# A change to a kernel

A Trainium2 kernel in Tile for eight cores. Each change is traced through the code before it is run; then its result is given, and at the end why.

## The inputs

From the reference program:

~~~python
D_MODEL = 1024
BATCH = 1
SEQ = 1024
DEPTH = 1
DEC_BATCH = 1
DEC_SEQ = 256
PAST_LEN = 128
N_FGROUPS = 4
FGROUP_DIM = 64
F_WIDTH = N_FGROUPS * FGROUP_DIM
N_HEADS = 6
QK_NOPE_DIM = 128
QK_ROPE_DIM = 64
V_HEAD_DIM = 128
QK_HEAD_DIM = QK_NOPE_DIM + QK_ROPE_DIM
Q_LORA_RANK = 384
KV_LORA_RANK = 256
ATTN_WIDTH = N_HEADS * V_HEAD_DIM
MIX_WIDTH = F_WIDTH + ATTN_WIDTH
IN_WIDTH = F_WIDTH + Q_LORA_RANK + KV_LORA_RANK + QK_ROPE_DIM
D_FF = ((8 * D_MODEL // 3 + 255) // 256) * 256
ROPE_THETA = 10000.0
EPS = 1e-6
Q_BLOCK = 128
SM_SCALE = 1.0 / math.sqrt(QK_HEAD_DIM)
kernel_name = "fnet_mla_parallel_encoder"
_drawn_inputs = setup_float32
def setup_float32(seed: int = 0) -> dict:
    key = jax.random.key(0)
    ks = jax.random.split(key, 16)
    f32 = jnp.float32
    def w(k, shape, fan_in):
        return jax.random.normal(k, shape, f32) * (fan_in ** -0.5)
    def gain(k, shape):
        return 1.0 + 0.02 * jax.random.normal(k, shape, f32)
    return {
        "x_prompt": jax.random.normal(ks[0], (BATCH, SEQ, D_MODEL), f32),
        "x_sample": jax.random.normal(ks[1], (DEC_BATCH, DEC_SEQ, D_MODEL), f32),
        "norm_mix_g": gain(ks[2], (DEPTH, D_MODEL)),
        "w_in": w(ks[3], (DEPTH, D_MODEL, IN_WIDTH), D_MODEL),
        "q_norm_g": gain(ks[4], (DEPTH, Q_LORA_RANK)),
        "w_q_up": w(ks[5], (DEPTH, Q_LORA_RANK, N_HEADS * QK_HEAD_DIM), Q_LORA_RANK),
        "kv_norm_g": gain(ks[6], (DEPTH, KV_LORA_RANK)),
        "w_kv_up": w(ks[7], (DEPTH, KV_LORA_RANK, N_HEADS * (QK_NOPE_DIM + V_HEAD_DIM)), KV_LORA_RANK),
        "w_out": w(ks[8], (DEPTH, MIX_WIDTH, D_MODEL), MIX_WIDTH),
        "norm_ffn_g": gain(ks[9], (DEPTH, D_MODEL)),
        "w_gate": w(ks[10], (DEPTH, D_MODEL, D_FF), D_MODEL),
        "w_up": w(ks[11], (DEPTH, D_MODEL, D_FF), D_MODEL),
        "w_down": w(ks[12], (DEPTH, D_FF, D_MODEL), D_FF),
        "final_norm_g": gain(ks[13], (D_MODEL,)),
    }
def setup_float32(seed=0):
    import zlib
    import numpy as np
    out = dict(_drawn_inputs(seed))
    spreads = {}
    factors = {'norm_mix_g': 6.766,
     'q_norm_g': 8.0,
     'kv_norm_g': 8.0,
     'norm_ffn_g': 4.049,
     'final_norm_g': 2.742}
    for name, (base, spread) in spreads.items():
        noise = np.random.default_rng([zlib.crc32(name.encode()), seed]).standard_normal(out[name].shape)
        drawn = base * np.exp(spread * noise) if base else spread * noise
        out[name] = __import__('jax').numpy.asarray(drawn.astype(out[name].dtype))
    for name, factor in factors.items():
        out[name] = (out[name] * factor).astype(out[name].dtype)
    return out
def setup_inputs():
    return {k: jnp.asarray(v).astype(jnp.bfloat16) for k, v in setup_float32(0).items()}
~~~

## The kernel

This version passes the check below.

~~~python
import math
from contextlib import ExitStack
import numpy as np
import concourse.libnrt as L
from concourse import bass, mybir
BF = mybir.dt.bfloat16
FH = mybir.dt.float16
F32 = mybir.dt.float32
AF = mybir.ActivationFunctionType
ALU = mybir.AluOpType
AX = mybir.AxisListType
EPS = 1e-6
SCALE = 1.0 / math.sqrt(192.0)
ALL = [list(range(8))]
def input_shard_spec():
    eight = ("core_a", "core_b", "hbm")
    return {
        "x_prompt": (None, eight, None),
        "x_sample": (None, eight, None),
        "w_gate": (None, None, "hbm"),
        "w_up": (None, None, "hbm"),
        "w_down": (None, "hbm", None),
    }
def _tables():
    inv = 1.0 / (10000.0 ** (np.arange(0, 64, 2, dtype=np.float64) / 64.0))
    rope = np.zeros((8, 128, 2, 160), np.float32)
    for r in range(8):
        pos = np.concatenate([r * 128 + np.arange(128), r * 32 + np.arange(32)])
        ang = inv[np.arange(128) % 32][:, None] * pos[None, :]
        rope[r, :, 0] = np.cos(ang)
        sgn = np.where(np.arange(128) % 64 < 32, -1.0, 1.0)[:, None]
        rope[r, :, 1] = np.sin(ang) * sgn
    dp = np.zeros((8, 128, 8, 2, 128), np.float16)
    ds = np.zeros((8, 128, 2, 2, 32), np.float16)
    n = np.arange(8)[None, :] * 128 + np.arange(128)[:, None]
    p = np.arange(128)
    ns = (p // 16 * 32)[:, None] + np.arange(2)[None, :] * 16 + (p % 16)[:, None]
    for r in range(8):
        s = r * 128 + np.arange(128)
        a = 2 * np.pi * ((n[:, :, None] * s) % 1024) / 1024.0
        dp[r, :, :, 0] = np.cos(a) / 32.0
        dp[r, :, :, 1] = np.sin(a) / 32.0
        s = r * 32 + np.arange(32)
        a = 2 * np.pi * ((ns[:, :, None] * s) % 256) / 256.0
        ds[r, :, :, 0] = np.cos(a) / 16.0
        ds[r, :, :, 1] = np.sin(a) / 16.0
    seq = np.concatenate([dp.reshape(8, 128, 2048), ds.reshape(8, 128, 128)], axis=2)
    m = np.arange(64)
    a = 2 * np.pi * ((m[:, None] * m[None, :]) % 64) / 64.0
    cst = np.zeros((128, 3, 128), np.float16)
    cst[:, 0] = np.eye(128)
    for g in range(2):
        cst[g * 64:g * 64 + 64, 1, g * 64:g * 64 + 64] = np.cos(a) / 8.0
        cst[g * 64:g * 64 + 64, 2, g * 64:g * 64 + 64] = -np.sin(a) / 8.0
    return rope.reshape(8 * 128, 320), seq.reshape(8 * 128, 2176), cst.reshape(128, 384)
def kernel(tc, ins, outs):
    nc = tc.nc
    rope_np, seq_np, cst_np = _tables()
    rope_d = nc.inline_tensor(rope_np, name="rope_tab")
    seq_d = nc.inline_tensor(seq_np, name="seq_tab")
    cst_d = nc.inline_tensor(cst_np, name="cst_tab")
    mm = nc.tensor.matmul
    NB = 11
    NA = 6
    def kp(ap):
        return ap.rearrange("(k p) c -> p k c", p=128)
    with ExitStack() as es:
        P = es.enter_context(tc.sbuf_pool(name="cst", bufs=1))
        WK = es.enter_context(tc.sbuf_pool(name="wk", bufs=2))
        PB = es.enter_context(tc.psum_pool(name="psb", bufs=2))
        PS = es.enter_context(tc.psum_pool(name="ps", bufs=4))
        kv_guard = tc.sbuf_pool(name="kv", bufs=1, side="right", reuse_waits="tile")
        KV = kv_guard.__enter__()
        e_guard = tc.sbuf_pool(name="early", bufs=1, side="left", reuse_waits="tile")
        E = e_guard.__enter__()
        def bank(shape):
            t = PS.tile([128, 512], F32, tag="ps", name="ps")
            n = int(np.prod(shape))
            if len(shape) == 1:
                return t[:, 0:n]
            if len(shape) == 2:
                return t[:, 0:n].rearrange("p (a b) -> p a b", b=shape[1])
            return t[:, 0:n].rearrange("p (a b c) -> p a b c", b=shape[1], c=shape[2])
        def big():
            return PB.tile([128, 1024], F32, tag="big", name="big")
        def after(inst, gate, sync=True):
            tc.add_manual_dep(inst.ins, gate.ins.name, mybir.DependencyInfo(
                mybir.DependencyClass.Sync if sync else mybir.DependencyClass.NoSync, mybir.DependencyReason.DATA),
                reason="order of the DMA queue")
        KA = KV.tile([128, 8, 4, 128], FH, name="KA")
        KB = KV.tile([128, 8, 3, 128], FH, name="KB")
        KS = KV.tile([128, 8, 7, 32], FH, name="KS")
        VA = KV.tile([128, 8, 384], FH, name="VA")
        VB = KV.tile([128, 8, 640], FH, name="VB")
        VS = KV.tile([128, 2, 1024], FH, name="VS")
        hall = P.tile([128, 2, 8, 160], FH, name="hall")
        drP = P.tile([128, 1024], BF, name="drP")
        drS = P.tile([128, 256], BF, name="drS")
        goP = P.tile([128, 8, 1024], BF, name="goP")
        goS = P.tile([128, 8, 256], BF, name="goS")
        cc = es.enter_context(tc.collective(
            replica_groups=ALL,
            shared_outs=[KA[:], KB[:], KS[:], VA[:], VB[:], VS[:], hall[:, 1, :, :], drP[:], drS[:], goP[:], goS[:]],
            sems=12))
        sKA, sKB, sKS, sVA, sVB, sVS, sHP, sHS, sDP, sDS, sGP, sGS = cc.sems
        nc.scalar.preload_act_table_set("natural_log_exp_and_others")
        pid = nc.sync.partition_id()
        xP = P.tile([128, 1024], BF, name="xP")
        xS = P.tile([128, 1024], BF, name="xS")
        w_in = E.tile([128, 8, 960], BF, name="w_in")
        w_q = E.tile([128, 3, 1152], BF, name="w_q")
        w_kv = E.tile([128, 2, 1536], BF, name="w_kv")
        w_out = P.tile([128, 8, 1024], BF, name="w_out")
        rope = E.tile([128, 2, 160], F32, name="rope")
        seq = E.tile([128, 2176], FH, name="seq")
        cst = P.tile([128, 3, 128], FH, name="cst")
        grow = E.tile([21, 128], BF, name="grow")
        gfin = P.tile([128, 1024], BF, name="gfin")
        wguA = P.tile([128, 2, 8, NA * 128], BF, name="wguA")
        nc.vector.memset(xS[:], 0.0)
        wi = kp(ins["w_in"][0, :, :])
        nc.sync.dma_start(out=xP[:], in_=ins["x_prompt"][0, :, :])
        nc.sync.dma_start(out=xS[0:32, :], in_=ins["x_sample"][0, :, :])
        nc.scalar.dma_start(out=cst[:], in_=cst_d[:, :].rearrange("p (a b) -> p a b", a=3))
        nc.scalar.dma_start(out=grow[0:8, :], in_=ins["norm_mix_g"][0, :].rearrange("(k p) -> k p", p=128))
        nc.sync.dma_start(out=w_in[:, :, 640:960], in_=wi[:, :, 640:960])
        nc.scalar.dma_start(out=grow[8:11, :], in_=ins["q_norm_g"][0, :].rearrange("(k p) -> k p", p=128))
        nc.scalar.dma_start(out=grow[11:13, :], in_=ins["kv_norm_g"][0, :].rearrange("(k p) -> k p", p=128))
        nc.scalar.dma_start(out=grow[13:21, :], in_=ins["norm_ffn_g"][0, :].rearrange("(k p) -> k p", p=128))
        nc.sync.dma_start(out=rope[:], in_=rope_d[bass.ds(pid * 128, 128), :].rearrange("p (a b) -> p a b", a=2))
        nc.sync.dma_start(out=w_kv[:], in_=kp(ins["w_kv_up"][0, :, :]))
        nc.sync.dma_start(out=w_in[:, :, 256:640], in_=wi[:, :, 256:640])
        nc.sync.dma_start(out=w_q[:], in_=kp(ins["w_q_up"][0, :, :]))
        ones = P.tile([128, 3, 128], BF, name="ones")
        nc.vector.memset(ones[:, 0, :], 1.0 / 256.0)
        nc.vector.memset(ones[:, 1, :], 1.0 / 128.0)
        nc.vector.memset(ones[:, 2, :], 1.0 / 1024.0)
        epst = P.tile([128, 4], F32, name="epst")
        nc.vector.memset(epst[:, 0:1], EPS)
        nc.vector.memset(epst[:, 1:2], 3.0 * EPS)
        nc.vector.memset(epst[:, 2:3], -0.5)
        nc.vector.memset(epst[:, 3:4], math.log(SCALE))
        ss = P.tile([128, 2], F32, name="ss")
        nc.vector.memset(ss[:], 1.0)
        ident = cst[:, 0, :]
        identb = P.tile([128, 128], BF, name="identb")
        nc.vector.tensor_copy(identb[:], ident)
        pair = P.tile([128, 128], F32, name="pair")
        def rstd(out, in_, e=0, log_scale=False):
            m = in_.shape[0]
            nc.scalar.activation(out, in_, AF.Ln, bias=epst[0:m, e:e + 1])
            if log_scale:
                nc.scalar.activation(out, out, AF.Exp, scale=-0.5, bias=epst[0:m, 3:4])
            else:
                nc.scalar.activation(out, out, AF.Exp, scale=-0.5)
        xnP = E.tile([128, 1024], FH, name="xnP")
        xnS = E.tile([128, 1024], FH, name="xnS")
        junk = P.tile([128, 1024], BF, name="junk")
        junkS = E.tile([32, 1024], BF, name="junkS")
        rsx = P.tile([128, 2], F32, name="rsx")
        nc.scalar.activation(junk[:], xP[:], AF.Square, scale=1.0 / 32.0, accum_out=ss[:, 0:1])
        nc.vector.scalar_tensor_tensor(junkS[:], xS[0:32, :], 1.0 / 1024.0, xS[0:32, :], op0=ALU.mult, op1=ALU.mult,
                                       accum_out=ss[0:32, 1:2])
        rstd(rsx[:], ss[:])
        nc.vector.tensor_scalar(xnP[:], xP[:], rsx[:, 0:1], None, op0=ALU.mult)
        nc.vector.tensor_scalar(xnS[:], xS[:], rsx[:, 1:2], None, op0=ALU.mult)
        gT = P.tile([128, 21], F32, name="gT")
        gps = bank([21])
        mm(gps, lhsT=grow[:, :], rhs=identb[0:21, 0:21], start=True, stop=True)
        nc.vector.tensor_copy(gT[:], gps)
        nc.vector.tensor_scalar(gT[:, 8:11], gT[:, 8:11], math.sqrt(3.0), None, op0=ALU.mult)
        xnT = E.tile([128, 8, 160], FH, name="xnT")
        for k0 in range(0, 8, 2):
            ps = bank([2, 160])
            for j in range(2):
                k = k0 + j
                mm(ps[:, j, 0:128], lhsT=xnP[:, k * 128:k * 128 + 128], rhs=ident, start=True, stop=True)
                mm(ps[:, j, 128:160], lhsT=xnS[:, k * 128:k * 128 + 128], rhs=ident[:, 0:32], start=True, stop=True)
            if k0 % 4 == 0:
                nc.vector.tensor_tensor(xnT[:, k0:k0 + 2, :], ps, gT[:, k0:k0 + 2].unsqueeze(2).broadcast_to([128, 2, 160]),
                                        op=ALU.mult)
            else:
                for j in range(2):
                    k = k0 + j
                    nc.scalar.activation(xnT[:, k, :], ps[:, j, :], AF.Copy, scale=gT[:, k:k + 1])
        KAo = E.tile([128, 4, 128], FH, name="KAo")
        KBo = E.tile([128, 3, 128], FH, name="KBo")
        KSo = E.tile([128, 7, 32], FH, name="KSo")
        VAo = E.tile([128, 384], FH, name="VAo")
        VBo = E.tile([128, 640], FH, name="VBo")
        VSo = E.tile([32, 1024], FH, name="VSo")
        ckvg = E.tile([128, 2, 160], FH, name="ckvg")
        sqkv = E.tile([128, 2, 160], BF, name="sqkv")
        for b in range(2):
            ps = bank([160])
            for k in range(8):
                mm(ps, lhsT=w_in[:, k, 640 + b * 128:768 + b * 128], rhs=xnT[:, k, :], start=k == 0, stop=k == 7)
            nc.scalar.activation(sqkv[:, b, :], ps, AF.Square)
            nc.vector.tensor_scalar(ckvg[:, b, :], ps, gT[:, 11 + b:12 + b], None, op0=ALU.mult)
        ps = bank([160])
        for b in range(2):
            mm(ps, lhsT=ones[:, 0, :], rhs=sqkv[:, b, :], start=b == 0, stop=b == 1)
        rkv = E.tile([128, 160], F32, name="rkv")
        rstd(rkv[:], ps)
        def rope_mm(ps, w, k0, k1, cols, rhs):
            for k in range(k0, k1):
                for e in range(2):
                    mm(ps[e * 64:e * 64 + 64, 0, :], lhsT=w[:, k, cols[e]:cols[e] + 64], rhs=rhs[:, k, :],
                       start=k == k0, stop=k == k1 - 1, tile_position=(0, e * 64))
            for k in range(k0, k1):
                for e in range(4):
                    c = cols[e // 2] + 32 * (1 - e % 2)
                    mm(ps[e * 32:e * 32 + 32, 1, :], lhsT=w[:, k, c:c + 32], rhs=rhs[:, k, :],
                       start=k == k0, stop=k == k1 - 1, tile_position=(0, e * 32))
        ps = bank([2, 160])
        rope_mm(ps, w_in, 0, 8, (896, 896), xnT)
        rt = WK.tile([128, 2, 160], F32, name="rt", tag="rt")
        nc.vector.tensor_tensor(rt[:], ps, rope[:], op=ALU.mult)
        nc.vector.tensor_tensor(KAo[:, 3, :], rt[:, 0, 0:128], rt[:, 1, 0:128], op=ALU.add)
        nc.vector.tensor_tensor(KSo[:, 6, :], rt[:, 0, 128:160], rt[:, 1, 128:160], op=ALU.add)
        def khead(g, dst):
            ps = bank([3, 160])
            for j in range(3):
                c = (g * 3 + j) * 256
                for b in range(2):
                    mm(ps[:, j, :], lhsT=w_kv[:, b, c:c + 128], rhs=ckvg[:, b, :], start=b == 0, stop=b == 1)
            nc.vector.tensor_tensor(dst[:, 0:3, :], ps[:, :, 0:128], rkv[:, 0:128].unsqueeze(1).broadcast_to([128, 3, 128]),
                                    op=ALU.mult)
            nc.vector.tensor_tensor(KSo[:, 3 * g:3 * g + 3, :], ps[:, :, 128:160],
                                    rkv[:, 128:160].unsqueeze(1).broadcast_to([128, 3, 32]), op=ALU.mult)
        def bcast(dst, src, sem, pat="R p f -> S p R f", **kw):
            cc.remote_dma_broadcast_einops(dst, src, remote_sem=sem, repeat=pat, **kw)
            return cc.last_trigger
        khead(0, KAo)
        bcast(KA[:].rearrange("p r a b -> p r (a b)"), KAo[:].rearrange("p a b -> p (a b)"), sKA)
        psr = bank([2])
        for b in range(2):
            mm(psr[:, 0:1], lhsT=sqkv[:, b, 0:128], rhs=ones[:, 0, 0:1], start=b == 0, stop=b == 1)
        for b in range(2):
            mm(psr[0:32, 1:2], lhsT=sqkv[:, b, 128:160], rhs=ones[:, 0, 0:1], start=b == 0, stop=b == 1)
        rkt = E.tile([128, 2], F32, name="rkt")
        rstd(rkt[:, 0:1], psr[:, 0:1])
        rstd(rkt[0:32, 1:2], psr[0:32, 1:2])
        wv = w_kv[:].rearrange("p k (h t c) -> p k h t c", h=6, t=2)
        def vhead(g, M, t0, dst, col):
            ps = bank([3, 128])
            for b in range(2):
                mm(ps[0:M], lhsT=ckvg[:, b, t0:t0 + M], rhs=wv[:, b, 3 * g:3 * g + 3, 1, :], start=b == 0, stop=b == 1)
            nc.scalar.activation(dst.rearrange("p (a b) -> p a b", a=3), ps[0:M], AF.Copy, scale=rkt[0:M, col:col + 1])
        vhead(0, 128, 0, VAo[:], 0)
        tva = bcast(VA[:], VAo[:], sVA)
        gate = P.tile([1, 4], F32, name="gate")
        g1 = nc.gpsimd.memset(gate[:, 0:1], 0.0)
        after(g1, tva, sync=False)
        dw = nc.sync.dma_start(out=w_in[:, :, 0:256], in_=wi[:, :, 0:256])
        after(dw, g1)
        khead(1, KBo)
        bcast(KB[:].rearrange("p r a b -> p r (a b)"), KBo[:].rearrange("p a b -> p (a b)"), sKB)
        bcast(KS[:].rearrange("p r a b -> p r (a b)"), KSo[:].rearrange("p a b -> p (a b)"), sKS)
        vhead(1, 128, 0, VBo[:, 0:384], 0)
        for g in range(2):
            vhead(g, 32, 128, VSo[:, 384 * g:384 * g + 384], 1)
        cqg = E.tile([128, 3, 160], FH, name="cqg")
        sqq = E.tile([128, 3, 160], BF, name="sqq")
        for b in range(3):
            ps = bank([160])
            for k in range(8):
                mm(ps, lhsT=w_in[:, k, 256 + b * 128:384 + b * 128], rhs=xnT[:, k, :], start=k == 0, stop=k == 7)
            nc.scalar.activation(sqq[:, b, :], ps, AF.Square)
            nc.vector.tensor_scalar(cqg[:, b, :], ps, gT[:, 8 + b:9 + b], None, op0=ALU.mult)
        ps = bank([160])
        for b in range(3):
            mm(ps, lhsT=ones[:, 1, :], rhs=sqq[:, b, :], start=b == 0, stop=b == 2)
        rq = E.tile([128, 160], F32, name="rq")
        rstd(rq[:], ps, 1, log_scale=True)
        csq = E.tile([128, 2, 160], F32, name="csq")
        nc.vector.tensor_tensor(csq[:], rope[:], rq[:].unsqueeze(1).broadcast_to([128, 2, 160]), op=ALU.mult)
        qT = P.tile([128, 6, 160], FH, name="qT")
        qrz = P.tile([128, 6, 160], FH, name="qrz")
        nc.gpsimd.memset(qrz[:], 0.0)
        for g in range(2):
            ps = bank([3, 160])
            for j in range(3):
                h = 3 * g + j
                for b in range(3):
                    mm(ps[:, j, :], lhsT=w_q[:, b, h * 192:h * 192 + 128], rhs=cqg[:, b, :], start=b == 0, stop=b == 2)
            nc.vector.tensor_tensor(qT[:, 3 * g:3 * g + 3, :], ps, rq[:].unsqueeze(1).broadcast_to([128, 3, 160]), op=ALU.mult)
        for j in range(3):
            ps = bank([2, 160])
            rope_mm(ps, w_q, 0, 3, (j * 384 + 128, j * 384 + 320), cqg)
            rt = WK.tile([128, 2, 160], F32, name="rt", tag="rt")
            nc.vector.tensor_tensor(rt[:], ps, csq[:], op=ALU.mult)
            for e in range(2):
                q = slice(e * 64, e * 64 + 64)
                nc.vector.tensor_tensor(qrz[q, 2 * j + e, :], rt[q, 0, :], rt[q, 1, :], op=ALU.add)
        cc.wait_inc(sKA, 16, acquire=[KA[:]])
        cc.wait_inc(sVA, 16, acquire=[VA[:]])
        for (M, t0, dst) in ((128, 0, VBo[:, 384:640]), (32, 128, VSo[:, 768:1024])):
            ps = bank([256])
            for k in range(8):
                mm(ps[0:M], lhsT=xnT[:, k, t0:t0 + M], rhs=w_in[:, k, 0:256], start=k == 0, stop=k == 7)
            nc.scalar.activation(dst, ps[0:M], AF.Copy)
        bcast(VB[:], VBo[:], sVB)
        tvs = bcast(VS[:], VSo[:], sVS, "R (t p) f -> S (R p) t f", sizes={"t": 2})
        g2 = nc.gpsimd.memset(gate[:, 1:2], 0.0)
        after(g2, tvs, sync=False)
        cc.wait_inc(sKB, 16, acquire=[KB[:]])
        cc.wait_inc(sKS, 16, acquire=[KS[:]])
        cc.wait_inc(sVB, 16, acquire=[VB[:]])
        cc.wait_inc(sVS, 16, acquire=[VS[:]])
        nc.vector.memset(goP[:], 0.0)
        nc.vector.memset(goS[:], 0.0)
        nc.vector.memset(pair[:], 0.0)
        for a in range(4):
            for b in range(4):
                nc.vector.tensor_copy(pair[a * 32:a * 32 + 32, b * 32:b * 32 + 32], cst[a * 32:a * 32 + 32, 0, a * 32:a * 32 + 32])
        def load(out, in_):
            d = nc.sync.dma_start(out=out, in_=in_)
            after(d, g2)
        load(seq[:], seq_d[bass.ds(pid * 128, 128), :])
        for c in range(2):
            load(w_out[:, :, c * 512:c * 512 + 512], kp(ins["w_out"][0, :, :])[:, :, c * 512:c * 512 + 512])
        wg = kp(ins["w_gate"][0, :, :])
        wu = kp(ins["w_up"][0, :, :])
        wd = kp(ins["w_down"][0, :, :])
        for b in range(0, NA, 2):
            for v, w in enumerate((wg, wu)):
                load(wguA[:, v, :, b * 128:b * 128 + 256], w[:, :, b * 128:b * 128 + 256])
        mixT = P.tile([128, 8, 160], FH, name="mixT")
        def prompt_head(h):
            K = KA if h < 3 else KB
            S = big()
            for c in range(2):
                sl = S[:, c * 512:c * 512 + 512]
                mm(sl, lhsT=qT[:, h, 0:128], rhs=K[:, 4 * c:4 * c + 4, h % 3, :], start=True, stop=False)
                mm(sl, lhsT=qrz[:, h, 0:128], rhs=KA[:, 4 * c:4 * c + 4, 3, :], start=False, stop=True)
            mx = WK.tile([128, 4], F32, name="mx", tag="mx")
            nc.vector.reduce_max(mx[:, 0:1], S[:], axis=AX.X, negate=True)
            Pt = WK.tile([128, 1024], FH, name="Pt", tag="Pt")
            nc.scalar.activation(Pt[:], S[:], AF.Exp, bias=mx[:, 0:1], accum_out=mx[:, 2:3])
            nc.vector.reciprocal(mx[:, 3:4], mx[:, 2:3])
            dg = WK.tile([128, 128], FH, name="dg", tag="dg")
            nc.vector.tensor_scalar(dg[:], ident, mx[:, 3:4], None, op0=ALU.mult)
            PT = WK.tile([128, 8, 128], FH, name="PT", tag="PT")
            for c in range(2):
                ps = bank([4, 128])
                for j in range(4):
                    r = 4 * c + j
                    mm(ps[:, j, :], lhsT=Pt[:, r * 128:r * 128 + 128], rhs=dg[:], start=True, stop=True)
                if c == 0:
                    nc.scalar.activation(PT[:, 0:4, :], ps, AF.Copy)
                else:
                    nc.vector.tensor_copy(PT[:, 4:8, :], ps)
            ps = bank([128])
            for r in range(8):
                v = VA[:, r, h * 128:h * 128 + 128] if h < 3 else VB[:, r, h * 128 - 384:h * 128 - 256]
                mm(ps, lhsT=v, rhs=PT[:, r, :], start=r == 0, stop=r == 7)
            nc.scalar.activation(mixT[:, 2 + h, 0:128], ps, AF.Copy)
        def sample_heads(g, nh):
            M = nh * 32
            ps = bank([256])
            for e in range(nh):
                h = g * 4 + e
                sl = ps[e * 32:e * 32 + 32, :]
                mm(sl, lhsT=qT[:, h, 128:160], rhs=KS[:, :, h, :], start=True, stop=False, tile_position=(0, e * 32))
                mm(sl, lhsT=qrz[:, h, 128:160], rhs=KS[:, :, 6, :], start=False, stop=True, tile_position=(0, e * 32))
            mx = WK.tile([128, 4], F32, name="mx", tag="mx")
            Pt = WK.tile([128, 2, 8, 16], FH, name="Pts", tag="Pts")
            if M < 128:
                nc.vector.memset(mx[:], 1.0)
                nc.vector.memset(Pt[:], 0.0)
            nc.vector.reduce_max(mx[0:M, 0:1], ps[0:M], axis=AX.X, negate=True)
            nc.scalar.activation(Pt[0:M].rearrange("p t r i -> p r t i"), ps[0:M].rearrange("p (r t i) -> p r t i", r=8, t=2),
                                 AF.Exp, bias=mx[0:M, 0:1], accum_out=mx[0:M, 2:3])
            nc.vector.reciprocal(mx[:, 3:4], mx[:, 2:3])
            dg = WK.tile([128, 128], FH, name="dg", tag="dg")
            nc.vector.tensor_scalar(dg[:], ident, mx[:, 3:4], None, op0=ALU.mult)
            PT = WK.tile([128, 2, 128], FH, name="PTs", tag="PTs")
            ps2 = bank([2, 128])
            for t in range(2):
                mm(ps2[:, t, :], lhsT=Pt[:, t, :, :].rearrange("p r i -> p (r i)"), rhs=dg[:], start=True, stop=True)
            nc.vector.tensor_copy(PT[:], ps2)
            ps3 = bank([4, 32])
            for e in range(nh):
                h = g * 4 + e
                for t in range(2):
                    mm(ps3[:, e, :], lhsT=VS[:, t, h * 128:h * 128 + 128], rhs=PT[:, t, e * 32:e * 32 + 32],
                       start=t == 0, stop=t == 1)
            nc.vector.tensor_copy(mixT[:, 2 + 4 * g:2 + 4 * g + nh, 128:160], ps3[:, 0:nh, :])
        ab = E.tile([128, 2, 2, 160], FH, name="ab")
        def fourier(f):
            ps = bank([2, 128])
            for r in range(8):
                mm(ps.rearrange("p a b -> p (a b)"), lhsT=VB[:, r, 384 + f * 128:512 + f * 128],
                   rhs=seq[:, r * 256:r * 256 + 256], start=r == 0, stop=r == 7)
            nc.scalar.activation(ab[:, f, :, 0:128], ps, AF.Copy)
            ps = bank([2, 32])
            for t in range(2):
                mm(ps.rearrange("p a b -> p (a b)"), lhsT=VS[:, t, 768 + f * 128:896 + f * 128],
                   rhs=seq[:, 2048 + t * 64:2112 + t * 64], start=t == 0, stop=t == 1)
            nc.vector.tensor_copy(ab[:, f, :, 128:160], ps)
            ps = bank([160])
            mm(ps, lhsT=cst[:, 1, :], rhs=ab[:, f, 0, :], start=True, stop=False)
            mm(ps, lhsT=cst[:, 2, :], rhs=ab[:, f, 1, :], start=False, stop=True)
            nc.vector.tensor_copy(mixT[:, f, :], ps)
        for h in range(5):
            prompt_head(h)
        sample_heads(0, 4)
        prompt_head(5)
        sample_heads(1, 2)
        for f in range(2):
            fourier(f)
        e_guard.__exit__(None, None, None)
        lt_guard = tc.sbuf_pool(name="late", bufs=1, side="left", reuse_waits="tile")
        LT = lt_guard.__enter__()
        wguB = LT.tile([128, 2, 8, (NB - NA) * 128], BF, name="wguB")
        for b in range(NA, NB, 2):
            hi = min(NB, b + 2)
            for v, w in enumerate((wg, wu)):
                load(wguB[:, v, :, (b - NA) * 128:(hi - NA) * 128], w[:, :, b * 128:hi * 128])
        dsP = LT.tile([128, 1024], BF, name="dsP")
        dsS = LT.tile([128, 256], BF, name="dsS")
        oP = LT.tile([128, 1024], BF, name="oP")
        oS = LT.tile([128, 256], BF, name="oS")
        x2b = LT.tile([128, 8, 160], BF, name="x2b")
        x2g = LT.tile([128, 8, 160], F32, name="x2g")
        sq2 = LT.tile([128, 8, 160], BF, name="sq2")
        actP = LT.tile([128, NB, 2, 128], BF, name="actP")
        actS = LT.tile([128, NB, 2, 32], BF, name="actS")
        kv_guard.__exit__(None, None, None)
        wd_guard = tc.sbuf_pool(name="wd", bufs=1, side="right", reuse_waits="tile")
        WD = wd_guard.__enter__()
        wdn = WD.tile([128, NB, 1024], BF, name="wdn")
        for b in range(0, NB, 4):
            hi = min(NB, b + 4)
            load(wdn[:, b:hi, :], wd[:, b:hi, :])
        gfS = P.tile([128, 256], BF, name="gfS")
        for q in range(4):
            load(gfS[q * 32:q * 32 + 32, :], ins["final_norm_g"][q * 256:q * 256 + 256].unsqueeze(0).broadcast_to([32, 256]))
        load(gfin[:], ins["final_norm_g"][:].unsqueeze(0).broadcast_to([128, 1024]))
        sp = big()
        for d in range(8):
            ps = bank([160])
            for i, k in enumerate((2, 3, 4, 5, 6, 7, 0, 1)):
                mm(ps, lhsT=w_out[:, k, d * 128:d * 128 + 128], rhs=mixT[:, k, :], start=i == 0, stop=i == 7)
                if i == 0:
                    mm(ps[:, 0:128], lhsT=xP[:, d * 128:d * 128 + 128], rhs=identb[:], start=False, stop=False)
                    mm(ps[:, 128:160], lhsT=xS[:, d * 128:d * 128 + 128], rhs=identb[:, 0:32], start=False, stop=False)
            nc.scalar.activation(sq2[:, d, :], ps, AF.Square)
            nc.scalar.activation(x2g[:, d, :], ps, AF.Copy, scale=gT[:, 13 + d:14 + d])
            nc.vector.tensor_copy(x2b[:, d, :], ps)
            mm(sp[:, 0:160], lhsT=ones[:, 2, :], rhs=sq2[:, d, :], start=d == 0, stop=d == 7)
        r2 = LT.tile([128, 160], F32, name="r2")
        rstd(r2[:], sp[:, 0:160])
        nc.scalar.preload_act_table(AF.Silu)
        for k0 in range(0, 8, 4):
            nc.vector.tensor_tensor(hall[:, 0, k0:k0 + 4, 0:128], x2g[:, k0:k0 + 4, 0:128],
                                    r2[:, 0:128].unsqueeze(1).broadcast_to([128, 4, 128]), op=ALU.mult)
        nc.vector.tensor_tensor(hall[:, 0, :, 128:160], x2g[:, :, 128:160],
                                r2[:, 128:160].unsqueeze(1).broadcast_to([128, 8, 32]), op=ALU.mult)
        def p2p_pair(dst, src, sem):
            for arm in tc.SwitchCoreId(engines=[mybir.EngineType.Pool], n=128):
                cc.remote_dma(dst, src, remote_sem=sem, pid=arm.pa.pnc ^ 1, routing_id=arm.pa.rid, dma_engine_mask=0xFFFF)
                cc.wait_inc(sem, 16, acquire=[dst])
        def p2p_gather(dst, src, sem):
            for arm in tc.SwitchCoreId(engines=[mybir.EngineType.Pool], n=128):
                r = arm.logical % 8
                base = arm.logical - r
                phys = [L.logical_to_physical_core_id(base + k) for k in range(8)]
                cc.remote_dma(dst[:, r, :], src, remote_sem=sem, pid=phys[0] % 8, routing_id=arm.pa.rid,
                              dma_engine_mask=L.get_dma_mask_from_physical(int(arm), phys[0]))
                if r == 0:
                    exp = sum(bin(L.get_dma_mask_from_physical(q, phys[0])).count("1") for q in phys)
                    cc.wait_inc(sem, exp, acquire=[dst])
        p2p_pair(hall[:, 1, :, :], hall[:, 0, :, :], sHP)
        def wslice(v, k, b):
            if b < NA:
                return wguA[:, v, k, b * 128:b * 128 + 128]
            return wguB[:, v, k, (b - NA) * 128:(b - NA) * 128 + 128]
        def act_out(b, act, ps, t0, n):
            sg = WK.tile([128, 2, n], F32, name="sg", tag="sg%d" % n)
            nc.scalar.activation(sg[:], ps[:, 0, :, :], AF.Silu)
            nc.vector.tensor_tensor(act[:, b, :, :], sg[:], ps[:, 1, :, :], op=ALU.mult)
        def gu_mm(ps, b, s0, s1, t0, n):
            for v in range(2):
                for k in range(8):
                    mm(ps[:, v, s0:s1, :], lhsT=wslice(v, k, b), rhs=hall[:, s0:s1, k, t0:t0 + n], start=k == 0, stop=k == 7)
        first = [bank([2, 2, 128]) for _ in range(3)]
        for b in range(3):
            gu_mm(first[b], b, 0, 1, 0, 128)
        for b in range(3):
            gu_mm(first[b], b, 1, 2, 0, 128)
            act_out(b, actP, first[b], 0, 128)
        for b in range(3, NB):
            ps = bank([2, 2, 128])
            gu_mm(ps, b, 0, 2, 0, 128)
            act_out(b, actP, ps, 0, 128)
        def downP(s, acc, last):
            for c in range(2):
                for b in range(NB):
                    mm(acc[:, c * 512:c * 512 + 512], lhsT=actP[:, b, s, :], rhs=wdn[:, b, c * 512:c * 512 + 512],
                       start=b == 0, stop=last and b == NB - 1)
        accR = big()
        downP(1, accR, True)
        nc.scalar.activation(dsP[:, 0:512], accR[:, 0:512], AF.Copy)
        nc.vector.tensor_copy(dsP[:, 512:1024], accR[:, 512:1024])
        p2p_pair(drP[:], dsP[:], sDP)
        acc = big()
        downP(0, acc, False)
        for k in range(8):
            mm(acc[:, k * 128:k * 128 + 128], lhsT=x2b[:, k, 0:128], rhs=identb[:], start=False, stop=k % 4 == 3)
        x3 = LT.tile([128, 1024], F32, name="x3")
        sf = LT.tile([128, 6], F32, name="sf")
        for c in range(2):
            sl = slice(c * 512, c * 512 + 512)
            nc.vector.tensor_tensor(x3[:, sl], acc[:, sl], drP[:, sl], op=ALU.add)
            nc.scalar.activation(junk[:, sl], x3[:, sl], AF.Square, scale=1.0 / 32.0, accum_out=sf[:, c:c + 1])
        nc.vector.scalar_tensor_tensor(sf[:, 2:3], sf[:, 0:1], EPS, sf[:, 1:2], op0=ALU.add, op1=ALU.add)
        nc.gpsimd.tensor_tensor(sf[:, 3:4], sf[:, 2:3], epst[:, 2:3], op=ALU.pow)
        nc.vector.scalar_tensor_tensor(oP[:], x3[:], sf[:, 3:4], gfin[:], op0=ALU.mult, op1=ALU.mult)
        p2p_gather(goP[:], oP[:], sGP)
        for r0 in range(0, 8, 2):
            nc.sync.dma_start(out=outs[0][0, r0 * 128:r0 * 128 + 256, :].rearrange("(r p) f -> p r f", r=2), in_=goP[:, r0:r0 + 2, :])
        for b in range(NB):
            ps = bank([2, 2, 32])
            gu_mm(ps, b, 0, 2, 128, 32)
            act_out(b, actS, ps, 128, 32)
        def downS(s, acc):
            for b in range(NB):
                for q in range(4):
                    mm(acc[q * 32:q * 32 + 32, :], lhsT=actS[:, b, s, :], rhs=wdn[:, b, q * 256:q * 256 + 256],
                       start=b == 0, stop=b == NB - 1, tile_position=(0, q * 32))
        ps = bank([256])
        downS(1, ps)
        nc.vector.tensor_copy(dsS[:], ps)
        p2p_pair(drS[:], dsS[:], sDS)
        ps = bank([256])
        downS(0, ps)
        psx = bank([256])
        for k in range(8):
            q = k // 2
            c = (k % 2) * 128
            mm(psx[q * 32:q * 32 + 32, c:c + 128], lhsT=x2b[:, k, 128:160], rhs=identb[:], start=True, stop=True,
               tile_position=(0, q * 32))
        x3s = LT.tile([128, 256], F32, name="x3s")
        x2t = LT.tile([128, 256], F32, name="x2t")
        nc.vector.tensor_copy(x2t[:], psx)
        nc.vector.tensor_tensor(x2t[:], ps, x2t[:], op=ALU.add)
        nc.vector.tensor_tensor(x3s[:], x2t[:], drS[:], op=ALU.add)
        nc.scalar.activation(junk[:, 0:256], x3s[:], AF.Square, scale=1.0 / 32.0, accum_out=sf[:, 4:5])
        pst = bank([1])
        mm(pst, lhsT=pair[:], rhs=sf[:, 4:5], start=True, stop=True)
        sg2 = LT.tile([128, 2], F32, name="sg2")
        nc.vector.tensor_scalar(sg2[:, 0:1], pst, EPS, None, op0=ALU.add)
        nc.gpsimd.tensor_tensor(sg2[:, 1:2], sg2[:, 0:1], epst[:, 2:3], op=ALU.pow)
        nc.vector.scalar_tensor_tensor(oS[:], x3s[:], sg2[:, 1:2], gfS[:], op0=ALU.mult, op1=ALU.mult)
        p2p_gather(goS[:], oS[:], sGS)
        for q in range(4):
            nc.sync.dma_start(out=outs[1][0, :, q * 256:q * 256 + 256].rearrange("(r t) f -> t r f", r=8),
                              in_=goS[q * 32:q * 32 + 32, :, :])
        wd_guard.__exit__(None, None, None)
        lt_guard.__exit__(None, None, None)
~~~

## The check

Each version is built for the chip and then run in the instruction-level simulator with its race detector on. The run must end, and the outputs must be finite and agree with the reference within bounds. A version can fail by a data race, a semaphore race, a deadlock, NaN or inf, wrong values, a read of memory that it has not written, or a refusal by the build. The simulator fills memory that was never written with NaN and refuses most reads of bytes that still belong to an earlier tile. Tile gives a tile its slot at its first write; tiles of one tag take their slots in the order in which the code first writes them, while other ready work may be reordered; a deadlock over slots is found when the kernel is built.

## Change 1, to the kernel above

~~~diff
--- before.py
+++ after.py
@@ -59,6 +59,7 @@
     rope_d = nc.inline_tensor(rope_np, name="rope_tab")
     seq_d = nc.inline_tensor(seq_np, name="seq_tab")
     cst_d = nc.inline_tensor(cst_np, name="cst_tab")
+    pair_d = nc.inline_tensor(np.tile(np.eye(32, dtype=np.float32), (4, 4)), name="pair_tab")
     mm = nc.tensor.matmul
     NB = 11
     NA = 6
@@ -150,9 +151,8 @@
             m = in_.shape[0]
             nc.scalar.activation(out, in_, AF.Ln, bias=epst[0:m, e:e + 1])
             if log_scale:
-                nc.scalar.activation(out, out, AF.Exp, scale=-0.5, bias=epst[0:m, 3:4])
-            else:
-                nc.scalar.activation(out, out, AF.Exp, scale=-0.5)
+                return nc.scalar.activation(out, out, AF.Exp, scale=-0.5, bias=epst[0:m, 3:4])
+            return nc.scalar.activation(out, out, AF.Exp, scale=-0.5)
         xnP = E.tile([128, 1024], FH, name="xnP")
         xnS = E.tile([128, 1024], FH, name="xnS")
         junk = P.tile([128, 1024], BF, name="junk")
@@ -232,7 +232,7 @@
             cc.remote_dma_broadcast_einops(dst, src, remote_sem=sem, repeat=pat, **kw)
             return cc.last_trigger
         khead(0, KAo)
-        bcast(KA[:].rearrange("p r a b -> p r (a b)"), KAo[:].rearrange("p a b -> p (a b)"), sKA)
+        tka = bcast(KA[:].rearrange("p r a b -> p r (a b)"), KAo[:].rearrange("p a b -> p (a b)"), sKA)
         psr = bank([2])
         for b in range(2):
             mm(psr[:, 0:1], lhsT=sqkv[:, b, 0:128], rhs=ones[:, 0, 0:1], start=b == 0, stop=b == 1)
@@ -248,15 +248,17 @@
                 mm(ps[0:M], lhsT=ckvg[:, b, t0:t0 + M], rhs=wv[:, b, 3 * g:3 * g + 3, 1, :], start=b == 0, stop=b == 1)
             nc.scalar.activation(dst.rearrange("p (a b) -> p a b", a=3), ps[0:M], AF.Copy, scale=rkt[0:M, col:col + 1])
         vhead(0, 128, 0, VAo[:], 0)
-        tva = bcast(VA[:], VAo[:], sVA)
+        bcast(VA[:], VAo[:], sVA)
         gate = P.tile([1, 4], F32, name="gate")
         g1 = nc.gpsimd.memset(gate[:, 0:1], 0.0)
-        after(g1, tva, sync=False)
+        after(g1, tka, sync=False)
         dw = nc.sync.dma_start(out=w_in[:, :, 0:256], in_=wi[:, :, 0:256])
         after(dw, g1)
         khead(1, KBo)
         bcast(KB[:].rearrange("p r a b -> p r (a b)"), KBo[:].rearrange("p a b -> p (a b)"), sKB)
-        bcast(KS[:].rearrange("p r a b -> p r (a b)"), KSo[:].rearrange("p a b -> p (a b)"), sKS)
+        tks = bcast(KS[:].rearrange("p r a b -> p r (a b)"), KSo[:].rearrange("p a b -> p (a b)"), sKS)
+        for t in (goP, goS):
+            after(nc.gpsimd.memset(t[:].rearrange("p r f -> p (r f)").bitcast(F32), 0.0), tks, sync=False)
         vhead(1, 128, 0, VBo[:, 0:384], 0)
         for g in range(2):
             vhead(g, 32, 128, VSo[:, 384 * g:384 * g + 384], 1)
@@ -308,15 +310,10 @@
         cc.wait_inc(sKS, 16, acquire=[KS[:]])
         cc.wait_inc(sVB, 16, acquire=[VB[:]])
         cc.wait_inc(sVS, 16, acquire=[VS[:]])
-        nc.vector.memset(goP[:], 0.0)
-        nc.vector.memset(goS[:], 0.0)
-        nc.vector.memset(pair[:], 0.0)
-        for a in range(4):
-            for b in range(4):
-                nc.vector.tensor_copy(pair[a * 32:a * 32 + 32, b * 32:b * 32 + 32], cst[a * 32:a * 32 + 32, 0, a * 32:a * 32 + 32])
         def load(out, in_):
             d = nc.sync.dma_start(out=out, in_=in_)
             after(d, g2)
+        load(pair[:], pair_d[:, :])
         load(seq[:], seq_d[bass.ds(pid * 128, 128), :])
         for c in range(2):
             load(w_out[:, :, c * 512:c * 512 + 512], kp(ins["w_out"][0, :, :])[:, :, c * 512:c * 512 + 512])
@@ -451,8 +448,8 @@
             nc.vector.tensor_copy(x2b[:, d, :], ps)
             mm(sp[:, 0:160], lhsT=ones[:, 2, :], rhs=sq2[:, d, :], start=d == 0, stop=d == 7)
         r2 = LT.tile([128, 160], F32, name="r2")
-        rstd(r2[:], sp[:, 0:160])
-        nc.scalar.preload_act_table(AF.Silu)
+        rlast = rstd(r2[:], sp[:, 0:160])
+        after(nc.scalar.preload_act_table(AF.Silu), rlast, sync=False)
         for k0 in range(0, 8, 4):
             nc.vector.tensor_tensor(hall[:, 0, k0:k0 + 4, 0:128], x2g[:, k0:k0 + 4, 0:128],
                                     r2[:, 0:128].unsqueeze(1).broadcast_to([128, 4, 128]), op=ALU.mult)
~~~

### Trace

1. Hunks in order.
 a. Adds DRAM constant `pair_d`, `np.tile(np.eye(32), (4, 4))`, fp32.
 b. `rstd` returns its last ACT instruction; the arithmetic is unchanged.
 c. The KA broadcast's trigger is kept as `tka`.
 d. The VA broadcast's trigger is dropped; `g1` (Pool memset of `gate[:, 0:1]`) now follows `tka`, and `dw` still follows `g1`.
 e. The KS trigger is kept as `tks`; two Pool memsets zero `goP` and `goS` through an fp32 view, ordered behind it.
 f. The DVE memsets of `goP`, `goS`, `pair` and the sixteen DVE copies go; `load(pair[:], pair_d[:, :])` is added.
 g. The Silu table preload gets a NoSync edge from the last `rstd` instruction.
 No tag, PSUM bank, `cc.sems` entry or pool size changes.

2. Does `pair_d` hold what the removed copies built? The old loop wrote `pair[a*32:.., b*32:..]` from `cst[a*32:.., 0, a*32:..]`, a diagonal block of `np.eye(128)`, hence eye(32). For a=0, b=0, row 5 has its one in column 5. For a=2, b=1, row 69 has one in column 37. For a=3, b=3, row 127 has one in column 127. In the tiled array, entry (i, j) is 1 when i%32 equals j%32: 69%32=5 and 37%32=5, and so on. The shape is (4·32, 4·32) = (128, 128), fp32, the same as the tile `pair`, so the DMA casts nothing. The HWDGE queue may carry it, since it is a plain copy without a cast. Contents are identical.

3. Who writes `pair` before its reader, `mm(pst, lhsT=pair[:], rhs=sf[:, 4:5], ...)`? Only the new load. It covers all 128×128 elements, so the old memset is not missed. `load` is defined on the lines immediately before its first use, and `g2` was created above, after the VS broadcast. The DMA-to-TensorE dependency is a tracked tile write and read, and Tile supplies the semaphore. `pair` lives in `P` with `bufs=1` and a tag of its own, so its first write waits for no other tile. This closes on the load covering the tile.

4. Can the load hang behind `g2`? `after(d, g2)` is a Sync edge from a Pool memset, which follows `tvs`. `seq`, `w_out` and the weights already hang on the same instruction. The broadcasts of VB and VS need `VBo`, `VSo`, `w_in` and `xnT`, none of which reads `pair`. No cycle passes through the new DMA.

5. `g1` and `dw`. Old: `after(g1, tva, sync=False)`; new: `after(g1, tka, sync=False)`. Is some data protected by the later gate? `dw` writes `w_in[:, :, 0:256]`. Earlier readers of `w_in` use columns 640 to 960, and `cqg` uses 256 to 640. The columns 0:256 are first read in the loop producing `VBo[:, 384:640]`, with `rhs=w_in[:, k, 0:256]`, and that is a tracked read after `dw`. The reason string says "order of the DMA queue", a scheduling purpose. The DMA may now move beside the VA broadcast; its bytes are disjoint from `VAo` and `VA`. Could the earlier gate cause a hang? `tka` precedes it in the code, and the data it sends is `KAo`. `tva` has no other user left, so no undefined name remains; `tka` is bound before `g1`.

6. Legality of the Pool memsets. `goP[:]` is [128, 8, 1024] bf16, contiguous. The rearrangement gives [128, 8192], and the fp32 view [128, 4096], 16 KiB per partition. `goS` gives [128, 2048], then [128, 1024] fp32, 4 KiB. Both counts are even and both tiles are SBUF, which GpSimd may write; SBUF padding in Tile keeps the start at a 4-byte multiple. Zero has the same bits in either dtype, so every bf16 element becomes 0. Whether `bitcast` on a rearranged access pattern is accepted is not visible here; contiguity gives it no reason to fail.

7. Does anyone write or read `goP` before the memset in the new place? After the collective's opening, which names `goP[:]` in `shared_outs`, the first toucher in code is the memset itself; `p2p_gather(goP[:], oP[:], sGP)` comes far later, then the output DMAs. The same holds for `goS`. `goP` lives in `P` with `bufs=1` and a tag of its own, so its place is not altered by an earlier write into a different pool.

8. Can another core's gather write land in core 0's `goP` while core 0's memset still runs? Core k's `oP` needs its `hall`, which needs `mixT`, which needs VB, VA, KA, KB. For example, core 5 computes prompt heads 3 to 5 from `KB`, and `VB[:, 0..7, :]`, which holds core 0's part. So core 5's gather follows core 0's VB broadcast. On core 0 the memset is traced before the VB broadcast on the same Pool queue, but nothing explicit makes that broadcast follow the memset. Does that leave a race?

9. Following step 8: in the old code the memsets ran on DVE, traced after core 0's VB and VS broadcasts. `p2p_pair` goes only to the neighbour, so it gives cores 2..7 no order. The order may come from the collective's ready signals, if such a signal follows these local accesses to the destination: a peer waits for the receiver's signal, as Tile describes. Their emission is not printed. The memset is traced before the gather in the new code too, so it remains an earlier local access. It is now on Pool. The Trainium skill's GPSIMD page warns that consecutive Pool instructions are no barrier between Q7 cores and that a wait on the producer's completion semaphore is needed; that is a dependency on a tracked tile, whose semaphores Tile owns. Moving it earlier also puts `wait_inc` on sKA, sVA, sKB and others between. The remaining doubt is that unseen handshake.

10. Cores with r ≠ 0 never receive. They read `goP` only as their memset left it, through `nc.sync.dma_start(... in_=goP[:, r0:r0 + 2, :])`. The write covers all eight rows, so no NaN is read. The trip r0=6 reads rows 6 and 7, inside the 4096 words.

11. Pool queue neighbours of the memsets: before them the KS trigger, after them the `qrz` memset and the waits on sKA and sVA. `after(..., tks, sync=False)` is an edge on one engine provided the trigger is a Pool instruction; `g1` and `g2` use the same form on Pool memsets. The KS trigger needs `KSo`, complete after both `khead` calls and the rope add. Neither memset is awaited by any KS input. The memsets wait for no data from another core, so no cross-core cycle appears; the waits merely come a few microseconds later.

12. Removed DVE block: the memsets carried no explicit wait of their own, and the `cc.wait_inc` lines above them stay. `cst` is still read through `ident` and `fourier`. No reader lost a producer.

13. `rlast`. `rstd` without `log_scale` returns the Exp activation; other callers ignore the value. The edge puts the Silu preload after that Exp on ACT, both on one engine, so NoSync is enough. The Exp depends on `sp`, not on the preload, so no cycle. The later ACT functions are Silu, Copy and Square; the Exp and Ln users precede it, and the last two statistics use `pow` on Pool. An extra table switch is thus less likely than before. `after` needs `.ins` from the preload's return value; what it returns is not printed.

14. Weighing. No value changes, and every moved write still precedes its readers. The riskiest new access is Pool's memset of `goP` against peers' gather writes; it stays traced ahead of `p2p_gather(goP[:], oP[:], sGP)`, which keeps it under the same handshake. The builder calls `bitcast` and the preload's return value leave a smaller doubt. The forecast is a pass.

Verdict before the run: it passes the check (chance of passing: 83 in 100).

### Result

The version failed with a data race.

~~~text
concourse.bass_interp.WorkerRaceCondition: Worker process crashed during simulation: 1 (exit code 1)
Worker 1 raised bass_rust.RaceCondition: Multi-core race on goP_121: prior op issued by core 0, current op issued by core 3 (detected on core 0)
WRITE(goP_121) without proper synchronization with prior op WRITE(goP_121) which is core 0 Pool instruction #7, but this WRITE is only synchronized with core 0 Pool instructions through #6.
Prior Instruction I-339 :  PL Memset out=[dt.float32@goP_121_set:[[4096, 128], [1, 4096]]] mode=Const constant=0  layer=timed_kernel
Current Instruction I-1852 :  PL RemoteDMAHostgenTriggerAnt wait:S[monotonic_255]>=R[Pool_monotonic_255_cnt] out=[dt.bfloat16@goP_121_set+3072:[[8192, 128], [1, 1024]]] in=[dt.bfloat16@oP_847_set:[[1024, 128], [1, 1024]]] local_sem_update=SyncUpdate(sync_type='semaphore', id=126, ant_name='DMAHOSTGEN1_88', update_mode='sem-add-imm', update_value=16, update_reg=None) dma_engine_masks=[65535] alu_ops=[0] n_srcs=[1] n_dsts=[1] dst_core_ids=[4] dst_routing_ids=[0] dst_write_sems=[111] dst_write_sem_names=['collective_10_88'] src_core_ids=[256] src_read_sems=[256] src_read_sem_names=['']  layer=tim [cut]
Prior Instruction Traceback:
File "kernel.py", line 261, in kernel
after(nc.gpsimd.memset(t[:].rearrange("p r f -> p (r f)").bitcast(F32), 0.0), tks, sync=False)
Current Instruction Traceback:
File "kernel.py", line 518, in kernel
p2p_gather(goP[:], oP[:], sGP)
File "kernel.py", line 467, in p2p_gather
cc.remote_dma(dst[:, r, :], src, remote_sem=sem, pid=phys[0] % 8, routing_id=arm.pa.rid,
~~~

## Trying a fix

Steps 8 and 9 raised this very race and left it to an unseen handshake. The message shows the order is absent: core 3's write into row 3 (offset 3072) of core 0's `goP_121` is ordered only behind core 0's Pool #6, while the memset is #7. The repair must supply completion of both memsets, for `goP` and `goS` alike, before something core 3's gather depends on.

~~~diff
--- before.py
+++ after.py
@@ -258,6 +258,9 @@
         bcast(KB[:].rearrange("p r a b -> p r (a b)"), KBo[:].rearrange("p a b -> p (a b)"), sKB)
         tks = bcast(KS[:].rearrange("p r a b -> p r (a b)"), KSo[:].rearrange("p a b -> p (a b)"), sKS)
+        zeroed = []
         for t in (goP, goS):
-            after(nc.gpsimd.memset(t[:].rearrange("p r f -> p (r f)").bitcast(F32), 0.0), tks, sync=False)
+            z = nc.gpsimd.memset(t[:].rearrange("p r f -> p (r f)").bitcast(F32), 0.0)
+            after(z, tks, sync=False)
+            zeroed.append(z)
         vhead(1, 128, 0, VBo[:, 0:384], 0)
         for g in range(2):
@@ -302,5 +305,7 @@
             for k in range(8):
                 mm(ps[0:M], lhsT=xnT[:, k, t0:t0 + M], rhs=w_in[:, k, 0:256], start=k == 0, stop=k == 7)
-            nc.scalar.activation(dst, ps[0:M], AF.Copy)
+            fo = nc.scalar.activation(dst, ps[0:M], AF.Copy)
+            for z in zeroed:
+                after(fo, z)
         bcast(VB[:], VBo[:], sVB)
         tvs = bcast(VS[:], VSo[:], sVS, "R (t p) f -> S (R p) t f", sizes={"t": 2})
~~~

The ACT copies into `VBo` and `VSo` now wait for both Pool memsets. The VB and VS sends follow those copies, and every peer's gather follows its reads of VB and VS, so the completion reaches all eight cores. The memsets depend on nothing behind these copies, so no cycle appears, and no tile or count changes. The doubt left is whether the manual edge becomes a semaphore wait here, as it does for `dw`, or whether another fault was hidden. Chance of passing: 85 in 100.

The patched version passed the check.

The run confirms that the race is gone once the ACT copies into `VBo` and `VSo` wait for both memsets; the patched version was not run on a chip. It cures the fault and keeps both memsets on Pool. It gives up those copies' freedom to run before the memsets finish. The edges at the `VSo` copy were not tested alone: `oP` also needs `VB`.

## Why change 1 failed

The rule that decides, from the Trainium skill's GPSIMD page: the issue of a later Pool instruction does not show that an earlier one has completed; a wait on its semaphore does. So receiving core 0's `VB` proved nothing about `goP`. Before the change the memset ran on `nc.vector`; what ordered it is not printed.

On a chip only the checker objects: the gather comes after attention and the whole FFN, long after a memset of 4096 words per partition issued before VB.

The trace in hindsight. Step 8 asked the right question: "nothing explicit makes that broadcast follow the memset. Does that leave a race?" Step 9 closed it wrongly with "it remains an earlier local access" and "whose semaphores Tile owns". It took an unprinted handshake to cover the memset, though it had just cited the warning about consecutive Pool instructions. The printed code showed the difference: `nc.vector.memset(goP[:], 0.0)` became `nc.gpsimd.memset`, on the engine that triggers the sends, and `after(..., tks, sync=False)` orders only the memset's start. The patched version adds the missing edge from its completion. Step 14 repeated "under the same handshake".

Steps 9 and 11 also count `wait_inc` calls as queue neighbours; they execute nothing and hold no engine. In step 9 the observation that `p2p_pair` reaches only the neighbour was sound.

To carry over. When the initialising write of a remotely written buffer moves onto the Pool queue that issues the sends, look for a semaphore edge from that write's completion to a send or signal the remote writer depends on; being issued earlier on the same queue is not enough.
